# A change to a kernel

A Trainium2 kernel in Tile for eight cores. Each change is traced through the code before it is run; then its result is given, and at the end why.

## The inputs

From the reference program:

~~~python
D_MODEL = 1024
BATCH = 1
SEQ = 256
DEPTH = 1
DA_HEADS = 4
DA_HD = 64
DA_WIDTH = DA_HEADS * 2 * DA_HD
ML_HEADS = 4
ML_HD = 128
ML_WIDTH = ML_HEADS * ML_HD
CONV_W = 4
CHUNK = 64
Q_BLOCK = 128
N_GROUPS = 4
EXPERTS_PER_GROUP = 8
TOP_K = 2
D_EXPERT = 256
EPS = 1e-6
IN_SIZES = (DA_WIDTH, DA_WIDTH, DA_WIDTH,
            2 * ML_WIDTH, ML_WIDTH, ML_WIDTH,
            2 * ML_HEADS,
            D_MODEL, D_MODEL)
N_IN = sum(IN_SIZES)
kernel_name = 'hybrid_diffattn_mlstm_hmoe_adaln'
_drawn_inputs = setup_float32
def setup_float32(seed: int = 0) -> dict:
    key = jax.random.key(0)
    ks = jax.random.split(key, 32)
    L, D, G, E, F = DEPTH, D_MODEL, N_GROUPS, EXPERTS_PER_GROUP, D_EXPERT
    nrm = lambda k, shape, s: jax.random.normal(k, shape, jnp.float32) * s
    f_bias = jnp.broadcast_to(jnp.linspace(3.0, 6.0, ML_HEADS, dtype=jnp.float32), (L, ML_HEADS))
    b_if = jnp.concatenate([nrm(ks[5], (L, ML_HEADS), 0.1),
                            f_bias + nrm(ks[6], (L, ML_HEADS), 0.1)], axis=-1)
    return {
        'x': nrm(ks[0], (BATCH, SEQ, D), 1.0),
        'c': nrm(ks[1], (BATCH, D), 1.0),
        'w_ada': nrm(ks[2], (L, D, 6 * D), 0.5 * D ** -0.5),
        'b_ada': nrm(ks[3], (L, 6 * D), 0.01),
        'norm1': 1.0 + nrm(ks[4], (L, D), 0.02),
        'w_in': nrm(ks[7], (L, D, N_IN), D ** -0.5),
        'b_if': b_if,
        'conv_w': nrm(ks[8], (L, CONV_W, 2 * ML_WIDTH), CONV_W ** -0.5),
        'conv_b': nrm(ks[9], (L, 2 * ML_WIDTH), 0.01),
        'lam_q1': nrm(ks[10], (L, DA_HD), 0.1),
        'lam_k1': nrm(ks[11], (L, DA_HD), 0.1),
        'lam_q2': nrm(ks[12], (L, DA_HD), 0.1),
        'lam_k2': nrm(ks[13], (L, DA_HD), 0.1),
        'diff_norm': 1.0 + nrm(ks[14], (L, 2 * DA_HD), 0.02),
        'mlstm_norm': 1.0 + nrm(ks[15], (L, ML_HD), 0.02),
        'w_br_a': nrm(ks[16], (L, DA_WIDTH, D), DA_WIDTH ** -0.5),
        'w_br_m': nrm(ks[17], (L, ML_WIDTH, D), ML_WIDTH ** -0.5),
        'w_out': nrm(ks[18], (L, D, D), D ** -0.5),
        'norm2': 1.0 + nrm(ks[19], (L, D), 0.02),
        'w_rg': nrm(ks[20], (L, D, G), D ** -0.5),
        'b_rg': nrm(ks[21], (L, G), 0.01),
        'w_re': nrm(ks[22], (L, D, G * E), D ** -0.5),
        'b_re': nrm(ks[23], (L, G * E), 0.01),
        'w_e1': nrm(ks[24], (L, G, E, D, F), D ** -0.5),
        'w_e3': nrm(ks[25], (L, G, E, D, F), D ** -0.5),
        'w_e2': nrm(ks[26], (L, G, E, F, D), F ** -0.5),
        'norm_f': 1.0 + nrm(ks[27], (D,), 0.02),
    }
def setup_float32(seed=0):
    import zlib
    import numpy as np
    out = dict(_drawn_inputs(seed))
    spreads = {}
    factors = {'b_ada': 4.398,
     'norm1': 6.064,
     'conv_b': 64.0,
     'lam_q1': 8.0,
     'lam_q2': 4.417,
     'diff_norm': 8.0,
     'mlstm_norm': 8.0,
     'norm2': 4.487,
     'b_rg': 8.0,
     'b_re': 8.0,
     'norm_f': 9.676}
    for name, (base, spread) in spreads.items():
        noise = np.random.default_rng([zlib.crc32(name.encode()), seed]).standard_normal(out[name].shape)
        drawn = base * np.exp(spread * noise) if base else spread * noise
        out[name] = __import__('jax').numpy.asarray(drawn.astype(out[name].dtype))
    for name, factor in factors.items():
        out[name] = (out[name] * factor).astype(out[name].dtype)
    return out
def setup_inputs():
    return {k: jnp.asarray(v).astype(jnp.bfloat16) for k, v in setup_float32(0).items()}
~~~

## The kernel

This version passes the check below. Parts that the changes do not touch are left out, as marked.

~~~python
import numpy as np
import ml_dtypes
from concourse import mybir
import concourse.bass as bass
F32 = mybir.dt.float32
BF = mybir.dt.bfloat16
F16 = mybir.dt.float16
AF = mybir.ActivationFunctionType
ALU = mybir.AluOpType
AX = mybir.AxisListType
EPS = 1e-6
TAGS = {
    "w2": "A", "htf0": "B", "gt2b": "B", "htf1": "B1", "h2g": "B1", "x_sb": "C", "h2row": "K", "XT": "D", "wada1": "D",
    "eo": "E", "og_": "F", "w_g": "G", "ym": "G",  "fo": "I",
    "xo": "I", "hT": "K", "yr5": "C", "junk2": "L", "gth": "N", "sl": "N", "xg": "K", "w_head": "E",
"t1": "qk", "t2": "W", "o2": "cvx", "h2b": "Pm", "h2": "U", "x2": "raw", "xa": "og", "xs2": "og2",
    "ktmp": "Pt", "dq": "cv", "dk": "th", "sc": "qk", "pr": "W", "A": "Pm", "At": "Pt", "p1": "U",
}
CAP = 64
ALLC = ("core_a", "core_b", "hbm")
GROUPS = [list(range(8))]
def input_shard_spec():
    return {
        "w_ada": (None, ALLC, None),
        "c": (None, ALLC),
        "w_e1": (None, None, ALLC, None, None),
        "w_e3": (None, None, ALLC, None, None),
        "w_e2": (None, None, ALLC, None, None),
    }
def _core_tables():
    s = np.arange(128)
    tabs = np.zeros((8, 128, 640), np.float32)
    small = np.zeros((8, 128, 2), np.float32)
    ok = s[:, None] >= s[None, :]
    d = (s[:, None] - s[None, :]).astype(np.float32)
    for r in range(8):
        slope = 2.0 ** (-8.0 * ((r >> 1) + 1) / 4)
# ... lines 38 to 42 left out
def _static_tables():
    ident = np.eye(128)
    ones = np.ones((128, 128))
    t16 = np.tile(np.eye(16), (8, 1))
    tri = (np.arange(128)[:, None] < np.arange(128)[None, :]) * 1.0
    iota = np.tile((np.arange(4)[:, None] * 512 + 1 + np.arange(CAP)[None, :]).reshape(-1), (128, 1))
    jbase = np.tile(np.tile(np.arange(4) * 512 + 1.0, 2), (128, 1))
    a = np.concatenate([ident, ones, t16], axis=1).astype(ml_dtypes.bfloat16)
    b = np.concatenate([tri, iota, jbase], axis=1).astype(np.float16)
    return a, b
def kernel(tc, ins, outs):
    nc = tc.nc
    out = outs[0]
    V, S, P, T, SP = nc.vector, nc.scalar, nc.gpsimd, nc.tensor, nc.sync
    ET = mybir.EngineType
    tabs_t, small_t = (nc.inline_tensor(a, name=n) for a, n in zip(_core_tables(), ("tabs_t", "small_t")))
    ca_t, cb_t = (nc.inline_tensor(a, name=n) for a, n in zip(_static_tables(), ("ca_t", "cb_t")))
    def wait_for(ins_, prev):
        tc.add_manual_dep(ins_.ins, prev.ins.name, mybir.DependencyInfo(mybir.DependencyClass.Sync, mybir.DependencyReason.DATA), reason="pace")
    with tc.sbuf_pool(name="sb", bufs=1) as sb, tc.psum_pool(name="ps", bufs=8) as psp, tc.manual_schedule(engines={ET.PE, ET.Activation, ET.SP, ET.DVE}):
        def psum(dt=F32):
            return psp.tile([128, 512 if dt == F32 else 1024], dt, name="pst", tag="ps")
        def tl(shape, dt=F32, name=None):
            return sb.tile(list(shape), dt, name=name, tag=TAGS.get(name, name))
        def warm(n, cols=256):
            ps = psum()
            for _ in range(n):
                T.matmul(ps[:, 0:cols], lhsT=wz[:, 0:128], rhs=wz[:, 0:cols], start=True, stop=True)
# ... lines 71 to 94 left out
        pid = nc.partition_id()
        hh = nc.s_assert_within(pid >> 1, 0, 3, skip_runtime_bounds_check_because="partition_id() is below 8, so half of it is below 4")
        ff = pid & 1
        w_in = ins["w_in"][0].rearrange("(k p) n -> p k n", p=128)
# ... lines 99 to 101 left out
        def load(o, i, eng=SP, depth=4):
            d = eng.dma_start(out=o, in_=i)
            if len(paced) >= depth:
                wait_for(d, paced[-depth])
            paced.append(d)
            return d
        def load_head(i, k0=0, k1=8):
            load(w_head[:, k0:k1, i * 128:(i + 1) * 128], w_in[:, k0:k1, bass.ds(ff * 1536 + hh * 128 + i * 512, 128)])
# ... lines 110 to 114 left out
        V.memset(epsb[:, 1:2], -0.5)
        V.memset(epsb[:, 2:3], -float(CAP))
        def rsqrt_act(o, ss, n, tmp):
            S.activation(tmp, ss, AF.Ln, bias=epsb[0:ss.shape[0], 0:1], scale=1.0 / n)
            S.activation(o, tmp, AF.Exp, scale=-0.5)
        sc_t = tl([128, 4], F32, "sc_t")
        S.activation(sc_t[:, 0:1], c_sb[:], AF.Exp, scale=-1.0)
        V.tensor_scalar(sc_t[:, 1:2], sc_t[:, 0:1], 1.0, None, op0=ALU.add)
        V.reciprocal(sc_t[:, 2:3], sc_t[:, 1:2])
        V.tensor_tensor(sc_t[:, 3:4], c_sb[:], sc_t[:, 2:3], op=ALU.mult)
        cs2 = tl([128, 2], BF, "cs2")
        V.tensor_copy(cs2[:, 0:1], sc_t[:, 3:4])
        V.tensor_tensor(cs2[:, 1:2], sc_t[:, 3:4], cs2[:, 0:1], op=ALU.subtract)
        cf = tl([128, 272], F32, "cf")
        V.tensor_copy(cf[:], ca[:])
# ... lines 130 to 134 left out
        def mod_part(w, nb, name):
            ncol = 16 * nb
            ps = psum()
            for j in range(ncol):
                T.matmul(ps[:, 2 * j:2 * j + 2], lhsT=w[:, j * 128:(j + 1) * 128], rhs=cs2[:], start=True, stop=True)
            part = tl([128, ncol], F32, name + "_part")
            V.tensor_reduce(part[:], ps[:, 0:2 * ncol].rearrange("p (j a) -> p j a", a=2), axis=AX.X, op=ALU.add)
            return part
        def mod_rows(part, nb, name):
            ps2 = psum()
            row = tl([16, nb, 128], F32, name + "_row")
            for b in range(nb):
                T.transpose(ps2[0:16, b * 128:(b + 1) * 128], part[:, b * 16:(b + 1) * 16], identf)
            return row, V.tensor_copy(row[:].rearrange("p b f -> p (b f)"), ps2[0:16, 0:nb * 128])
        def mod_send(part, nb, name):
            row, cp = mod_rows(part, nb, name)
            rec = tl([128, nb, 128], F32, name + "_rec")
            with tc.collective(replica_groups=GROUPS, shared_outs=[rec[:]], sems=1, stream=name) as cc:
                inc = cc.remote_dma_broadcast_einops(rec[:].rearrange("p b f -> p (b f)"), row[:].rearrange("p b f -> p (b f)"), remote_sem=cc.sems[0], repeat="R q f -> S (R q) f")
                cc.wait_inc(cc.sems[0], inc, acquire=[rec[:]])
            return rec, cp
        def mod_sum(rec, nb):
            ps = psum()
            for b in range(nb):
                T.matmul(ps[:, b * 16:(b + 1) * 16], lhsT=rec[:, b, :], rhs=t16f, start=True, stop=True)
            return ps
        warm(13)
        rec1, e1_src = mod_send(mod_part(wada1, 1, "e1"), 1, "e1")
        load_head(1, 0, 4)
# ... lines 164 to 191 left out
        SP.dma_start(out=xo[:], in_=x2d.rearrange("(t s) d -> s t d", t=2)[bass.ds(pid * 16, 16), :, :])
        cb = tl([128, 128 + 4 * CAP + 8], F16, "cb")
        trib, iotab, jbase = cb[:, 0:128], cb[:, 128:128 + 4 * CAP], cb[:, 128 + 4 * CAP:]
        w_br = tl([128, 8, 1024], BF, "w_br")
        for a, n in enumerate(("w_br_a", "w_br_m")):
            src = ins[n][0].rearrange("(k p) n -> p k n", p=128)
            for k in range(4):
                load(w_br[:, 4 * a + k, :], src[:, k, :], depth=4 - a)
        w_out = tl([128, 8, 1024], BF, "w_out")
        src = ins["w_out"][0].rearrange("(k p) n -> p k n", p=128)
# ... lines 202 to 214 left out
        for t in range(2):
            V.tensor_scalar(dg[:, t, 0, :], identb, rs[:, t:t + 1], None, op0=ALU.mult)
        for t in range(2):
            V.scalar_tensor_tensor(dg[:, t, 1, :], in0=identb, scalar=rs[:, t:t + 1], in1=dg[:, t, 0, :], op0=ALU.mult, op1=ALU.subtract)
        psP = psum(BF)
        T.transpose(psP[:, 0:64], prow[0:64, :], identb[0:64, 0:64])
# ... lines 221 to 225 left out
        def htf(k):
            return htfs[k // 4][:, k % 4, :]
        xps = []
        def x_t(k2):
            ps = psum()
            xps.append(ps)
            for kk in range(2):
                k = 2 * k2 + kk
                for t in range(2):
                    for a in range(2):
                        T.matmul(ps[:, kk * 256 + t * 128:kk * 256 + (t + 1) * 128], lhsT=x_sb[:, t, k * 128:(k + 1) * 128],
                                 rhs=dg[:, t, a, :], start=(a == 0), stop=(a == 1))
        warm(20)
        m1 = mod_sum(rec1, 1)
        b1 = tl([128, 8], F32, "b1")
# ... lines 241 to 256 left out
        def proj_a(k, a):
            st = dict(stop=(k == 7 and a == 1), skip_group_check=True)
            first = k == 0 and a == 0
            for t in range(2):
                T.matmul(if_ps[t], lhsT=hT[:, a, k, t * 128:(t + 1) * 128], rhs=wif2[k], start=(first and t == 0), **st)
            T.matmul(q_ps, lhsT=w_head[:, k, 0:128], rhs=hT[:, a, k, :], start=first, **st)
            T.matmul(k_ps, lhsT=w_head[:, k, 128:256], rhs=hT[:, a, k, :], start=first, **st)
        def h_lo(k):
            (P if k in (2, 5) else V).tensor_tensor(hT[:, 1, k, :], htf(k), hT[:, 0, k, :], op=ALU.subtract)
        for k in range(8):
            src = xps[k // 2][:, (k % 2) * 256:(k % 2) * 256 + 256]
            S.activation(htf(k), src, AF.Identity, bias=b1[:, k:k + 1], scale=s1[:, k:k + 1])
            V.tensor_copy(hT[:, 0, k, :], htf(k))
            if k > 0:
# ... lines 271 to 279 left out
        rowb = tl([128, 556], F32, "rowb")
        S.copy(rowb[:, 0:512], rb1[:, 0:512])
        V.tensor_copy(rowb[:, 512:556], rb2)
        V.tensor_copy(cT[:], psP[:, 64:74])
# ... lines 284 to 288 left out
        for a in range(2):
            P.tensor_scalar(gain[:, 1 + a, :], rowb[:, a * 128:(a + 1) * 128], smallc[:, a:a + 1], None, op0=ALU.mult)
        P.tensor_tensor(gain[:, 0, :], gain[:, 1, :], gain[:, 2, :], op=ALU.add)
        proj_a(6, 1)
# ... lines 293 to 296 left out
        def projR(w, t, c0, ncol, ps, k0=0, k1=8):
            for k in range(k0, k1):
                for a in range(2):
                    T.matmul(ps, lhsT=hT[:, a, k, t * 128:(t + 1) * 128], rhs=w[:, k, c0:c0 + ncol], start=(k == 0 and a == 0), stop=(k == 7 and a == 1))
# ... lines 301 to 306 left out
        BLK = ((0, 0), (1, 0), (1, 1))
        def scores(ps, lq, rk, start=True):
            T.matmul(ps[:, 128:384], lhsT=lq[:, 128:256], rhs=rk[:, 0:256], start=start, stop=True, skip_group_check=True)
            T.matmul(ps[:, 0:128], lhsT=lq[:, 0:128], rhs=rk[:, 0:128], start=False, stop=True, skip_group_check=True)
        def transposed(mat, mt):
            tp = [psum(), psum()]
            for i in (1, 2):
                T.transpose(tp[1][:, i * 128:(i + 1) * 128], mat[:, i * 128:(i + 1) * 128], identf)
            T.transpose(tp[0][:, 0:128], mat[:, 0:128], identf)
            S.copy(mt[:, 128:384], tp[1][:, 128:384])
            V.tensor_copy(mt[:, 0:128], tp[0][:, 0:128])
        def weighted(mt, o0):
            o1 = psum()[:, 0:128]
            T.matmul(o1, lhsT=mt[:, 128:256], rhs=v_sb[:, 0, :], start=True, stop=False)
            T.matmul(o1, lhsT=mt[:, 256:384], rhs=v_sb[:, 1, :], start=False, stop=True)
            T.matmul(o0, lhsT=mt[:, 0:128], rhs=v_sb[:, 0, :], start=True, stop=True)
            return o0, o1
        gbank = psum()
        T.matmul(gbank[:, 0:1], lhsT=wz[:, 0:128], rhs=wz[:, 0:1], start=True, stop=True)
        JS = ((1, slice(128, 384)), (0, slice(0, 128)))
        def gate(t, k0, k1):
            for k in range(k0, k1):
                T.matmul(gbank[:, t * 256:(t + 1) * 256], lhsT=hf[:, k, t * 128:(t + 1) * 128], rhs=w_g[:, k, :], start=(k == 0), stop=(k == 7))
        with tc.If(ff > 0) as cmp:
            ifv = tl([128, 2, 2], F32, "ifv")
            bif = rowb[:, 548:556][:, bass.ds(hh, 2, step=4)]
            V.tensor_tensor(ifv[:], if_bank[:, 0:4].rearrange("p (t a) -> p t a", t=2), bif.unsqueeze(1).broadcast_to([128, 2, 2]), op=ALU.add)
            lf = tl([128, 4, 2], F32, "lf")
            V.scalar_tensor_tensor(lf[:, 0, :], in0=ifv[:, :, 1], scalar=-1.0, in1=ifv[:, :, 1], op0=ALU.mult, op1=ALU.min)
# ... lines 336 to 338 left out
            S.activation(lf[:, 2, :], lf[:, 1, :], AF.Ln, bias=1.0)
            S.activation(cv[:, 1, :], k_ps, AF.Identity, bias=cT[:, 9:10], scale=cT[:, 7:8])
            S.preload_act_table_set("exp_and_others")
            def tap(a, j):
                sh = 3 - j
                V.scalar_tensor_tensor(cv[:, a, sh:256], in0=(q_ps, k_ps)[a][:, 0:256 - sh], scalar=cT[:, 4 * a + j:4 * a + j + 1], in1=cv[:, a, sh:256], op0=ALU.mult, op1=ALU.add)
            vo0, vo1 = psum()[:, 0:256], psum()[:, 0:256]
            projR(w_head, 0, 256, 256, vo0, 0, 4)
            V.scalar_tensor_tensor(lf[:, 3, :], in0=ifv[:, :, 1], scalar=0.0, in1=lf[:, 2, :], op0=ALU.min, op1=ALU.subtract)
            ub = psum()
            ups, bps = ub[:, 0:384], ub[:, 384:386]
# ... lines 350 to 357 left out
            u = tl([128, 2], F32, "u")
            V.tensor_tensor(u[:], ifv[:, :, 0], bps[:, 0:2], op=ALU.subtract)
            Bm = tl([128, 2], F32, "Bm")
            V.tensor_copy(Bm[:], bps[:, 0:2])
            tap(0, 0)
            tap(1, 0)
            ubc = [u[:, t:t + 1].broadcast_to([128, 128]) for t in range(2)]
            T.matmul(ups[:, 0:128], lhsT=identb, rhs=caus, start=False, stop=False, skip_group_check=True)
            T.matmul(ups[:, 256:384], lhsT=identb, rhs=caus, start=False, stop=False, skip_group_check=True)
# ... lines 367 to 369 left out
            og = tl([128, 2, 128], F32, "og")
            S.copy(v_sb[:, 0, :], vo0[:, 0:128])
            S.activation(og[:, 0, :], vo0[:, 128:256], AF.Tanh, scale=0.5)
            th = tl([128, 2, 256], F32, "th")
            qk = tl([128, 2, 256], F32, "qk")
            for a in range(2):
                S.activation(th[:, a, :], cv[:, a, :], AF.Tanh, scale=0.5)
            mm = tl([128, 4, 2], F32, "mm")
            V.tensor_reduce(mm[:, 0, 1:2], ups[:, 128:384], axis=AX.X, op=ALU.max)
# ... lines 379 to 385 left out
            W = tl([128, 384], F32, "W")
            for J, cs in JS:
                S.activation(W[:, cs], ups[:, cs], AF.Exp, bias=mm[:, 2, J:J + 1])
            V.tensor_tensor(mm[:, 3, :], mm[:, 2, :], Bm[:], op=ALU.subtract)
            emj = tl([128, 2], F32, "emj")
            S.activation(emj[:], mm[:, 3, :], AF.Exp)
            S.copy(v_sb[:, 1, :], vo1[:, 0:128])
            den = tl([128, 4, 2], F32, "den")
            Pm = tl([128, 384], F32, "Pm")
# ... lines 395 to 398 left out
            projR(w_head, 1, 384, 128, vo1[:, 128:256], 4, 8)
            S.activation(og[:, 1, :], vo1[:, 128:256], AF.Tanh, scale=0.5)
            V.scalar_tensor_tensor(den[:, 1, :], in0=den[:, 0, :], scalar=-1.0, in1=emj[:], op0=ALU.mult, op1=ALU.max)
            V.tensor_tensor(den[:, 2, :], den[:, 1, :], den[:, 0, :], op=ALU.max)
# ... lines 403 to 411 left out
        with cmp.Else():
            dq = tl([128, 256], F32, "dq")
            S.activation(dq[:], q_ps[:, 0:256], AF.Copy, scale=0.125)
            S.preload_act_table_set("exp_and_others")
            dk = tl([128, 256], F32, "dk")
# ... lines 417 to 419 left out
            S.activation(lams[:, 2:4], lams[:, 0:2], AF.Exp)
            V.tensor_tensor(lams[:, 4:5], lams[:, 3:4], lams[:, 2:3], op=ALU.subtract)
            V.tensor_scalar(lams[:, 5:6], lams[:, 4:5], -0.2, None, op0=ALU.add)
            vs = [psum()[:, 0:128], psum()[:, 0:128]]
            sps = [psum(), psum()]
# ... lines 425 to 435 left out
            for c in range(2):
                for J, cs in JS:
                    V.tensor_reduce(dm[:, c, J:J + 1], sps[c][:, cs], axis=AX.X, op=ALU.max, negate=True)
                for J, cs in JS:
                    S.activation(pr[:, c, cs], sps[c][:, cs], AF.Exp, bias=dm[:, c, J:J + 1], accum_out=rsum[:, c, J:J + 1])
            V.tensor_scalar(rr[:, 0, :], rsum[:, 0, :], lams[:, 5:6], None, op0=ALU.mult)
            A = tl([128, 384], F32, "A")
            V.reciprocal(rr[:, 1, :], rsum[:, 1, :])
# ... lines 444 to 446 left out
            for t in range(2):
                S.copy(v_sb[:, t, :], vs[t])
            At = tl([128, 384], F32, "At")
            warm(4)
            gate(0, 0, 6)
            transposed(A, At)
# ... lines 453 to 455 left out
            gate(1, 0, 8)
            warm(20)
            for J in (1, 0):
                V.tensor_scalar(raw[:, J, :], da_o[J], rr[:, 0, J:J + 1], None, op0=ALU.mult)
        S.activation(ysq[:, 1, :], raw[:, 1, :], AF.Square, scale=128 ** -0.5, accum_out=yst[:, 0, 1:2])
        V.scalar_tensor_tensor(ysq[:, 0, :], in0=raw[:, 0, :], scalar=1.0 / 128, in1=raw[:, 0, :], op0=ALU.mult, op1=ALU.mult, accum_out=yst[:, 0, 0:1])
        V.tensor_scalar(yst[:, 1, :], yst[:, 0, :], EPS, None, op0=ALU.add)
        P.tensor_tensor(yst[:, 2, :], yst[:, 1, :], epsb[:, 1:2].broadcast_to([128, 2]), op=ALU.pow)
        ymsg = tl([128, 2, 2, 128], BF, "ymsg")
        V.tensor_tensor(y[:], raw[:], gain[:, 0, :].unsqueeze(1).broadcast_to([128, 2, 128]), op=ALU.mult)
        S.activation(ymsg[:, 1, 0, :], y[:, 1, :], AF.Copy, scale=yst[:, 2, 1:2])
        S.activation(gth[:].rearrange("p t f -> p (t f)"), gbank[:, 0:512], AF.Tanh, scale=0.5)
        V.tensor_scalar(ymsg[:, 0, 0, :], y[:, 0, :], yst[:, 2, 0:1], None, op0=ALU.mult)
        for J in range(2):
            ylo_i = V.scalar_tensor_tensor(ymsg[:, J, 1, :], in0=y[:, J, :], scalar=yst[:, 2, J:J + 1], in1=ymsg[:, J, 0, :], op0=ALU.mult, op1=ALU.subtract)
        src = ins["w_out"][0].rearrange("(k p) n -> p k n", p=128)
        for k in range(2, 8):
# ... lines 473 to 475 left out
        SP.dma_start(out=cb[:], in_=cb_t[:])
        SP.dma_start(out=gf[:], in_=ins["norm_f"].rearrange("(a f) -> a f", a=1).broadcast_to([32, 1024]))
        w_r = tl([128, 8, 36], BF, "w_r")
        load(w_r[:, :, 0:4], ins["w_rg"][0].rearrange("(k p) n -> p k n", p=128))
        load(w_r[:, :, 4:36], ins["w_re"][0].rearrange("(k p) n -> p k n", p=128))
        w13 = tl([128, 4, 2, 8, 256], BF, "w13")
        def load_w13(j, depth=4):
            for a, n in enumerate(("w_e1", "w_e3")):
                src = ins[n][0, j, 0].rearrange("(k p) f -> p k f", p=128)
                for k in range(2):
                    load(w13[:, j, a, 4 * k:4 * k + 4], src[:, 4 * k:4 * k + 4, :], depth=depth)
        for j in range(3):
            load_w13(j, 4 if j < 2 else 3)
# ... lines 489 to 505 left out
        xoT = tl([128, 8, 32], F32, "xoT")
        S.copy(xoT[:].rearrange("p k s -> p (k s)"), xop[:, 0:256])
        S.preload_act_table_set("natural_log_exp_and_others")
        warm(1)
        yps = psum(BF)
        for ab in range(4):
            T.transpose(yps[:, ab * 128:(ab + 1) * 128], yrec[:, ab * 128:(ab + 1) * 128], identb)
        yT = tl([128, 2, 2, 4, 2, 16], BF, "yT")
        V.tensor_copy(yT[:].rearrange("p t b h a q -> p (t b h a q)"), yps[:, 0:512])
        yTv = yT[:].rearrange("p t b h a q -> p a h b t q")
        gpsT = psum(F16)
        idh = tl([128, 128], F16, "idh")
        P.tensor_copy(idh[:], identb)
        bp = [psum(), psum()]
        def branch(c, a):
            for d in range(4):
                for kt in range(4):
                    T.matmul(bp[c][:, (a * 4 + d) * 64:(a * 4 + d + 1) * 64], lhsT=w_br[:, a * 4 + kt, (4 * c + d) * 128:(4 * c + d + 1) * 128], rhs=yTv[:, a, kt], start=(kt == 0), stop=(kt == 3))
        t1 = tl([128, 2, 2, 4, 32], F32, "t1")
        t2 = tl([128, 2, 2, 4, 32], F32, "t2")
        mg = tl([128, 2, 4, 32], F32, "mg")
        mT = tl([128, 8, 64], BF, "mT")
        gv = gpsT[:, 0:512].rearrange("p (t a r q) -> p a r t q", t=2, a=2, r=8)
        gT = tl([128, 2, 8, 32], F32, "gT")
        def gated(c):
            pv = bp[c][:].rearrange("p (x b s) -> p x b s", x=8, b=2)
            V.tensor_tensor(t1[:, c].rearrange("p a d s -> p (a d) s"), pv[:, :, 1, :], t2[:, c].rearrange("p a d s -> p (a d) s"), op=ALU.add)
            V.tensor_tensor(t1[:, c], t1[:, c], gT[:, :, 4 * c:4 * c + 4, :], op=ALU.mult)
            V.tensor_tensor(mg[:, c], t1[:, c, 0], t1[:, c, 1], op=ALU.add)
            V.tensor_copy(mT[:, 4 * c:4 * c + 4, 0:32], mg[:, c])
            V.tensor_tensor(mT[:, 4 * c:4 * c + 4, 32:64], mg[:, c], mT[:, 4 * c:4 * c + 4, 0:32], op=ALU.subtract)
        for ta in range(4):
            T.transpose(gpsT[:, ta * 128:(ta + 1) * 128], grec[:, ta * 128:(ta + 1) * 128], idh[:])
        branch(0, 0)
        branch(0, 1)
        branch(1, 0)
        branch(1, 1)
        for a in range(2):
            S.activation(gT[:, a].rearrange("p r (t q) -> p r t q", t=2), gv[:, a], AF.Identity, bias=1.0)
        S.copy(t2[:, 0].rearrange("p a d s -> p (a d) s"), bp[0][:].rearrange("p (x b s) -> p x b s", x=8, b=2)[:, :, 0, :])
        S.copy(t2[:, 1].rearrange("p a d s -> p (a d) s"), bp[1][:].rearrange("p (x b s) -> p x b s", x=8, b=2)[:, :, 0, :])
        m2 = mod_sum(rec2, 2)
        m2s = tl([128, 32], F32, "m2s")
        S.copy(m2s[:], m2[:, 0:32])
        P.tensor_tensor(m2s[:], m2s[:], pT[:, 16:48], op=ALU.add)
        gt1 = tl([128, 8], F32, "gt1")
        P.tensor_scalar(gt1[:], m2s[:, 0:8], 0.5, None, op0=ALU.mult)
        sh2, gt2 = m2s[:, 8:16], m2s[:, 24:32]
        gt2h = tl([128, 2, 8], BF, "gt2h")
        s2 = tl([128, 8], F32, "s2")
        P.tensor_scalar(s2[:], m2s[:, 16:24], 1.0, None, op0=ALU.add)
        P.tensor_tensor(s2[:], s2[:], pT[:, 56:64], op=ALU.mult)
        P.tensor_copy(gt2h[:, 0], gt2)
        P.tensor_tensor(gt2h[:, 1], gt2, gt2h[:, 0], op=ALU.subtract)
        gated(0)
        with tc.block():
            tc.mark_branch_hint_location("overflow", hint=0, engines=[ET.PE])
            warm(4)
        ops = [psum(), psum()]
        def outp(c):
            for dt in range(8):
                for kt in range(4 * c, 4 * c + 4):
                    T.matmul(ops[c][:, dt * 64:(dt + 1) * 64], lhsT=w_out[:, kt, dt * 128:(dt + 1) * 128], rhs=mT[:, kt, :], start=(kt == 4 * c), stop=(kt == 4 * c + 3))
        outp(0)
        gated(1)
        outp(1)
        x2 = tl([128, 8, 32], F32, "x2")
        o2 = tl([128, 2, 8, 2, 32], F32, "o2")
        def bc(t):
            return t[:].unsqueeze(2).broadcast_to([128, 8, 32])
        xa = tl([128, 8, 32], F32, "xa")
        for c in range(2):
            V.tensor_tensor(o2[:, c].rearrange("p d b s -> p d (b s)"), ops[c][:].rearrange("p (d x) -> p d x", d=8), gt1[:].unsqueeze(2).broadcast_to([128, 8, 64]), op=ALU.mult)
            V.tensor_tensor(xa[:], o2[:, c, :, 0, :], xoT[:] if c == 0 else x2[:], op=ALU.add)
            V.tensor_tensor(x2[:], o2[:, c, :, 1, :], xa[:], op=ALU.add)
        sq = tl([128, 8, 32], F32, "sq")
        S.activation(sq[:], x2[:], AF.Square)
        xs2 = tl([128, 8, 32], F32, "xs2")
        V.tensor_tensor(xs2[:], x2[:], bc(s2), op=ALU.mult)
        sqr = tl([128, 32], F32, "sqr")
        V.tensor_reduce(sqr[:], sq[:].rearrange("p k s -> p s k"), axis=AX.X, op=ALU.add)
        warm(10)
        warm(30, 32)
        ssp = psum()
        T.matmul(ssp[:, 0:32], lhsT=onesf, rhs=sqr[:], start=True, stop=True)
        r2 = tl([128, 2, 32], F32, "r2")
        rsqrt_act(r2[:, 0, :], ssp[:, 0:32], 1024, r2[:, 1, :])
        h2 = tl([128, 8, 32], F32, "h2")
        V.tensor_tensor(xs2[:], xs2[:], r2[:, 0, :].unsqueeze(1).broadcast_to([128, 8, 32]), op=ALU.mult)
        h2b = tl([128, 2, 8, 32], BF, "h2b")
        V.tensor_tensor(h2[:], xs2[:], bc(sh2), op=ALU.add)
        V.tensor_copy(h2b[:, 0], h2[:])
        V.tensor_tensor(h2b[:, 1], h2[:], h2b[:, 0], op=ALU.subtract)
        hps = psum(BF)
        h2row = tl([32, 1024], BF, "h2row")
        for k in range(8):
            T.transpose(hps[0:32, k * 128:(k + 1) * 128], h2b[:, 0, k, :], identb)
        S.copy(h2row[:], hps[0:32, :])
        lps = psum()
        for a in range(2):
            for k in range(8):
                T.matmul(lps[0:32, 0:36], lhsT=h2b[:, a, k, :], rhs=w_r[:, k, :], start=(a == 0 and k == 0), stop=(a == 1 and k == 7))
        L = tl([32, 36], F32, "L")
        V.tensor_tensor(L[:], lps[0:32, 0:36], rowb[0:32, 512:548], op=ALU.add)
        gmx = tl([32, 1], F32, "gmx")
        V.tensor_reduce(gmx[:], L[:, 0:4], axis=AX.X, op=ALU.max)
        pen = tl([32, 4], F32, "pen")
        V.tensor_scalar(pen[:], L[:, 0:4], gmx[:, 0:1], -1e30, op0=ALU.is_lt, op1=ALU.mult)
        gsub = tl([32, 4], F32, "gsub")
        V.tensor_scalar(gsub[:], L[:, 0:4], gmx[:, 0:1], None, op0=ALU.subtract)
        gexp = tl([32, 4], F32, "gexp")
        gs = tl([32, 5], F32, "gs")
        S.activation(gexp[:], gsub[:], AF.Exp, accum_out=gs[:, 2:3])
        em = tl([32, 32], F32, "em")
        V.tensor_tensor(em[:].rearrange("p (g e) -> p g e", g=4), L[:, 4:36].rearrange("p (g e) -> p g e", g=4), pen[:].unsqueeze(2).broadcast_to([32, 4, 8]), op=ALU.add)
        top = tl([32, 8], F32, "top")
        V.max(out=top[:], in_=em[:])
        es = tl([32, 32], F32, "es")
        V.tensor_tensor(gs[:, 0:1], top[:, 1:2], top[:, 0:1], op=ALU.subtract)
        V.tensor_scalar(es[:], em[:], top[:, 0:1], None, op0=ALU.subtract)
        ex = tl([32, 32], F32, "ex")
        S.activation(gs[:, 1:2], gs[:, 0:1], AF.Exp)
        S.activation(ex[:], es[:], AF.Exp)
        S.preload_act_table_set("silu_and_others")
        sl2 = tl([32, 32], F32, "sl2")
        V.scalar_tensor_tensor(gs[:, 3:4], in0=gs[:, 1:2], scalar=1.0, in1=gs[:, 2:3], op0=ALU.add, op1=ALU.mult)
        V.reciprocal(gs[:, 4:5], gs[:, 3:4])
        V.tensor_scalar(sl2[:], em[:], top[:, 1:2], gs[:, 4:5], op0=ALU.is_ge, op1=ALU.mult)
        grow = tl([32, 32], F32, "grow")
        grow_i = V.tensor_tensor(grow[:], ex[:], sl2[:], op=ALU.mult)
        h2g = tl([128, 2, 1024], BF, "h2g")
        for t in range(2):
            with tc.collective(replica_groups=GROUPS, shared_outs=[h2g[:, t, :]], sems=1, stream="e4h%d" % t) as cc:
                inc = cc.remote_dma_broadcast_einops(h2g[:, t, :], h2row[16 * t:16 * t + 16, :], remote_sem=cc.sems[0], repeat="R q f -> S (R q) f")
                cc.wait_inc(cc.sems[0], inc, acquire=[h2g[:, t, :]])
        w2 = tl([128, 4, 2, 1024], BF, "w2")
        for j in range(4):
            src = ins["w_e2"][0, j, 0].rearrange("(k p) d -> p k d", p=128)
            for k in range(2):
                load(w2[:, j, k], src[:, k, :])
                if j == 0:
                    wait_for(paced[-1], grow_i)
            if j == 1:
                load_w13(3)
        gall = tl([128, 2, 32], F32, "gall")
        with tc.collective(replica_groups=GROUPS, shared_outs=[gall[:]], sems=1, stream="e4g") as cc:
            inc = sum(cc.remote_dma_broadcast_einops(gall[:, t, :], grow[16 * t:16 * t + 16, :], remote_sem=cc.sems[0], repeat="R q f -> S (R q) f") for t in range(2))
            cc.wait_inc(cc.sems[0], inc, acquire=[gall[:]])
        gt2b = tl([128, 1024], F32, "gt2b")
        for dh in range(2):
            gp = psum()
            for k in range(4):
                for a in range(2):
                    T.matmul(gp[:, k * 128:(k + 1) * 128], lhsT=gt2h[:, a, 4 * dh + k:4 * dh + k + 1].broadcast_to([128, 128]), rhs=identb, start=(a == 0), stop=(a == 1))
            S.copy(gt2b[:, dh * 512:(dh + 1) * 512], gp[:])
        pps = psum()
        cps = psum()
        T.matmul(pps[:, 0:8], lhsT=oneh[:], rhs=jbase[0:1, :], start=True, stop=False, skip_group_check=True)
        x2b = tl([128, 8, 32], BF, "x2b")
        P.tensor_copy(x2b[:], x2[:])
        warm(2)
        yp = {}
        for t in range(2):
            for dh in range(2):
                yp[t, dh] = psum()
                for i in range(2):
                    T.matmul(yp[t, dh][:, i * 256:(i + 1) * 256], lhsT=wz[:, 0:128], rhs=wz[:], start=(i == 0), stop=False, skip_group_check=True)
        gmine = gall[:].rearrange("p t (j e) -> p (t j) e", e=8)[:, :, bass.ds(pid, 1)].rearrange("p x o -> p (x o)")
        M4 = tl([128, 8], BF, "M4")
        V.tensor_scalar(M4[:], gmine, 0.0, None, op0=ALU.is_gt)
        T.matmul(pps[:, 0:4], lhsT=trib, rhs=M4[:, 0:4], start=False, stop=False, skip_group_check=True)
        T.matmul(pps[:, 4:8], lhsT=onesb, rhs=M4[:, 0:4], start=False, stop=False, skip_group_check=True)
        T.matmul(pps[:, 4:8], lhsT=trib, rhs=M4[:, 4:8], start=False, stop=True, skip_group_check=True)
        for t in range(2):
            T.matmul(cps[:, 0:4], lhsT=onesb, rhs=M4[:, 4 * t:4 * t + 4], start=(t == 0), stop=(t == 1))
        warm(4)
        over = tl([1, 6], F32, "over")
        S.activation(over[:, 0:4], cps[0:1, 0:4], AF.Relu, bias=epsb[0:1, 2:3], accum_out=over[:, 4:5])
        gsum = tl([128, 2], F32, "gsum")
        V.tensor_reduce(gsum[:], gmine.rearrange("p (t j) -> p t j", t=2), axis=AX.X, op=ALU.add)
        pos = tl([128, 2, 4], F32, "pos")
        slot = tl([128, 2], F32, "slot")
        for t in range(2):
            V.scalar_tensor_tensor(pos[:, t, :], in0=pps[:, t * 4:t * 4 + 4], scalar=1.0, in1=M4[:, t * 4:t * 4 + 4], op0=ALU.mult, op1=ALU.mult, accum_out=slot[:, t:t + 1])
        NS = 4 * CAP
        XT = tl([128, 8, NS], BF, "XT")
        GT = tl([128, 2, 2, 128], BF, "GT")
        def mask(slot, m):
            for t in range(2):
                V.tensor_scalar(m[:, t, :], iotab, slot[:, t:t + 1], None, op0=ALU.is_equal)
        def mask_g(slot, m):
            for t in range(2):
                V.tensor_scalar(m[:, t, :], iotab, slot[:, t:t + 1], gsum[:, t:t + 1], op0=ALU.is_equal, op1=ALU.mult)
        def gather(Sm):
            for k2 in range(4):
                gp = psum()
                for kk in range(2):
                    k = 2 * k2 + kk
                    for t in range(2):
                        T.matmul(gp[:, kk * NS:(kk + 1) * NS], lhsT=h2g[:, t, k * 128:(k + 1) * 128], rhs=Sm[:, t, :], start=(t == 0), stop=(t == 1))
                dst = XT[:, 2 * k2:2 * k2 + 2, :].rearrange("p k s -> p (k s)")
                if k2 % 2 == 1:
                    V.tensor_copy(dst, gp[:])
                else:
                    S.copy(dst, gp[:])
        def gates_t(SG):
            ps = psum(BF)
            for pr_ in range(2):
                for t in range(2):
                    T.transpose(ps[:, (pr_ * 2 + t) * 128:(pr_ * 2 + t + 1) * 128], SG[:, t, pr_ * 128:(pr_ + 1) * 128], identb)
            return ps
        hid = tl([128, 4, 2, CAP], BF, "hid")
        sl = tl([128, 4, 2, CAP], F32, "sl")
        eo = tl([128, 2, 1024], BF, "eo")
        ym = tl([128, 2, 2, 512], BF, "ym")
        def ffn1(j, hid_):
            fp = psum()
            for k in range(8):
                for w in range(2):
                    for f in range(2):
                        T.matmul(fp[:, (w * 2 + f) * CAP:(w * 2 + f + 1) * CAP], lhsT=w13[:, j, w, k, f * 128:(f + 1) * 128], rhs=XT[:, k, j * CAP:(j + 1) * CAP], start=(k == 0 and w == 0 and f == 0), stop=(k == 7), skip_group_check=True)
            S.activation(sl[:, j].rearrange("p f s -> p (f s)"), fp[:, 0:2 * CAP], AF.Silu)
            V.tensor_tensor(hid_[:, j].rearrange("p f s -> p (f s)"), sl[:, j].rearrange("p f s -> p (f s)"), fp[:, 2 * CAP:4 * CAP], op=ALU.mult)
        def ffn2(pr_, dh, hid_, eo_):
            op = psum()
            for f in range(2):
                for jj in range(2):
                    j = pr_ * 2 + jj
                    T.matmul(op[jj * 64:(jj + 1) * 64, :], lhsT=hid_[:, j, f, :], rhs=w2[:, j, f, dh * 512:(dh + 1) * 512], start=(f == 0), stop=(f == 1), skip_group_check=True)
            if dh == 0:
                V.tensor_tensor(eo_[:, 0:512], op[:], gt2b[:, 0:512], op=ALU.mult)
            else:
                S.copy(eo_[:, 512:1024], op[:])
        def scat(t, dh, pr_, gt_, eo_, stop=False):
            T.matmul(yp[t, dh][:], lhsT=gt_[:, pr_, t, :], rhs=eo_[:, dh * 512:(dh + 1) * 512], start=False, stop=stop, skip_group_check=True)
        def overflow():
            over_g = tl([128, 2, 8], F32, "over_g")
            V.tensor_tensor(over_g[:, 0, :], pos[:].rearrange("p t j -> p (t j)"), jbase, op=ALU.subtract)
            V.scalar_tensor_tensor(over_g[:, 1, :], in0=over_g[:, 0, :], scalar=float(CAP), in1=gmine, op0=ALU.is_ge, op1=ALU.mult)
            for t in range(2):
                tp = psum(BF)
                for k in range(8):
                    T.transpose(tp[:, k * 128:(k + 1) * 128], h2g[:, t, k * 128:(k + 1) * 128], identb)
                V.tensor_copy(XT[:, :, t * 128:(t + 1) * 128], tp[:].rearrange("p (k s) -> p k s", k=8))
            hd = hid[:].rearrange("p j f s -> p (j f s)")
            slf = sl[:].rearrange("p j f s -> p (j f s)")
            sums = [psum(), psum()]
            for j in range(4):
                tp = psum(BF)
                for t in range(2):
                    fp = psum()
                    for k in range(8):
                        T.matmul(fp[:], lhsT=XT[:, k, t * 128:(t + 1) * 128], rhs=w13[:, j, :, k, :], start=(k == 0), stop=(k == 7))
                    S.activation(slf[:, 0:256], fp[:, 0:256], AF.Silu)
                    V.scalar_tensor_tensor(hd[:, 0:256], in0=fp[:, 256:512], scalar=over_g[:, 1, 4 * t + j:4 * t + j + 1], in1=slf[:, 0:256], op0=ALU.mult, op1=ALU.mult)
                    for f in range(2):
                        T.transpose(tp[:, (2 * t + f) * 128:(2 * t + f + 1) * 128], hd[:, f * 128:(f + 1) * 128], identb)
                ht = ym[:, 0].rearrange("p t f -> p (t f)")
                V.tensor_copy(ht[:, 0:512], tp[:, 0:512])
                for t in range(2):
                    for f in range(2):
                        for dh, o in ((0, sums[t]), (1, yp[t, 1])):
                            T.matmul(o[:], lhsT=ht[:, (2 * t + f) * 128:(2 * t + f + 1) * 128], rhs=w2[:, j, f, dh * 512:(dh + 1) * 512], start=(dh == 0 and j == 0 and f == 0), stop=(dh == 0 and j == 3 and f == 1), skip_group_check=True)
            for t in range(2):
                V.tensor_tensor(eo[:, 0, t * 512:(t + 1) * 512], sums[t][:], gt2b[:, 0:512], op=ALU.mult)
                T.matmul(yp[t, 0][:], lhsT=identb, rhs=eo[:, 0, t * 512:(t + 1) * 512], start=False, stop=False, skip_group_check=True)
        Sm = tl([128, 2, NS], BF, "Sm")
        SG = tl([128, 2, NS], BF, "SG")
        mask(slot, Sm)
        any_over = nc.values_load(over[0:1, 4:5].bitcast(mybir.dt.int32), min_val=0, max_val=0x7F000000, skip_runtime_bounds_check_because="the bits of a float of 0 or more")
        with tc.If(any_over > 0, preferred_fallthrough_block=True, label="overflow"):
            overflow()
        gather(Sm)
        mask_g(slot, SG)
        ffn1(0, hid)
        gtps = gates_t(SG)
        S.copy(GT[:].rearrange("p a t s -> p (a t s)"), gtps[:, 0:512])
        ffn1(1, hid)
        ffn1(2, hid)
        ffn2(0, 0, hid, eo[:, 0])
        ffn2(0, 1, hid, eo[:, 0])
        ffn1(3, hid)
        for t in range(2):
            for dh in range(2):
                scat(t, dh, 0, GT, eo[:, 0])
        ffn2(1, 0, hid, eo[:, 1])
        ffn2(1, 1, hid, eo[:, 1])
        for dh in range(2):
            for t in range(2):
                scat(t, dh, 1, GT, eo[:, 1], stop=True)
                if dh == 0:
                    S.copy(ym[:, 0, t, :], yp[t, dh][:])
                else:
                    V.tensor_tensor(ym[:, 1, t, :], yp[t, dh][:], gt2b[:, 512:1024], op=ALU.mult)
        yr5 = tl([128, 2, 2, 512], BF, "yr5")
        fs = tl([32, 4], F32, "fs")
        xg = tl([32, 1024], BF, "xg")
        fo = tl([32, 1024], BF, "fo")
        x3 = []
        def gain_f(dh):
            V.tensor_tensor(xg[:, dh * 512:(dh + 1) * 512], x3[dh], gf[:, dh * 512:(dh + 1) * 512], op=ALU.mult)
        for dh in range(2):
            x3.append(psum()[0:32, :])
            for k in range(4):
                T.matmul(x3[dh][:, k * 128:(k + 1) * 128], lhsT=x2b[:, 4 * dh + k, :], rhs=identb, start=(k == 0), stop=False, skip_group_check=True)
        warm(12)
        for dh in range(2):
            with tc.collective(replica_groups=GROUPS, shared_outs=[yr5[:, dh]], sems=1, stream="e5%d" % dh) as cc:
                inc = cc.remote_dma_broadcast_einops(yr5[:, dh].rearrange("p t f -> p (t f)"), ym[:, dh].rearrange("p t f -> p (t f)"), remote_sem=cc.sems[0], rearrange="R (S q) f -> S (R q) f")
                cc.wait_inc(cc.sems[0], inc, acquire=[yr5[:, dh]])
            for t in range(2):
                T.matmul(x3[dh], lhsT=t32[:, t, :], rhs=yr5[:, dh, t, :], start=False, stop=(t == 1), skip_group_check=True)
            S.activation(junk[0:32, dh * 512:(dh + 1) * 512], x3[dh], AF.Square, scale=1.0 / 32, accum_out=fs[:, dh:dh + 1])
            if dh == 0:
                gain_f(0)
        V.scalar_tensor_tensor(fs[:, 2:3], in0=fs[:, 0:1], scalar=EPS, in1=fs[:, 1:2], op0=ALU.add, op1=ALU.add)
        P.tensor_tensor(fs[:, 3:4], fs[:, 2:3], epsb[0:32, 1:2], op=ALU.pow)
        gain_f(1)
        S.activation(fo[:, 0:256], xg[:, 0:256], AF.Copy, scale=fs[:, 3:4])
        V.tensor_scalar(fo[:, 256:1024], xg[:, 256:1024], fs[:, 3:4], None, op0=ALU.mult)
        og_ = tl([128, 2, 1024], BF, "og_")
        ov_ = out[0].rearrange("(t p) d -> t p d", p=128)
        for t in range(2):
            with tc.collective(replica_groups=GROUPS, shared_outs=[og_[:, t, :]], sems=1, stream="e6%d" % t) as cc:
                inc = cc.remote_dma_broadcast_einops(og_[:, t, :], fo[16 * t:16 * t + 16, :], remote_sem=cc.sems[0], repeat="R q f -> S (R q) f")
                cc.wait_inc(cc.sems[0], inc, acquire=[og_[:, t, :]])
            SP.dma_start(out=ov_[t], in_=og_[:, t, :])
~~~

## The check

Each version is built for the chip and then run in the instruction-level simulator with its race detector on. The run must end, and the outputs must be finite and agree with the reference within bounds. A version can fail by a data race, a semaphore race, a deadlock, NaN or inf, wrong values, a read of memory that it has not written, or a refusal by the build. The simulator fills memory that was never written with NaN and refuses most reads of bytes that still belong to an earlier tile. Tile gives a tile its slot at its first write; tiles of one tag take their slots in the order in which the code first writes them, while other ready work may be reordered; a deadlock over slots is found when the kernel is built.

## Change 1, to the kernel above

~~~diff
--- before.py
+++ after.py
@@ -663,7 +663,7 @@
         T.matmul(pps[:, 0:8], lhsT=oneh[:], rhs=jbase[0:1, :], start=True, stop=False, skip_group_check=True)
         x2b = tl([128, 8, 32], BF, "x2b")
         P.tensor_copy(x2b[:], x2[:])
-        warm(2)
+        warm(9)
         yp = {}
         for t in range(2):
             for dh in range(2):
@@ -739,46 +739,50 @@
         def scat(t, dh, pr_, gt_, eo_, stop=False):
             T.matmul(yp[t, dh][:], lhsT=gt_[:, pr_, t, :], rhs=eo_[:, dh * 512:(dh + 1) * 512], start=False, stop=stop, skip_group_check=True)
         def overflow():
-            over_g = tl([128, 2, 8], F32, "over_g")
-            V.tensor_tensor(over_g[:, 0, :], pos[:].rearrange("p t j -> p (t j)"), jbase, op=ALU.subtract)
-            V.scalar_tensor_tensor(over_g[:, 1, :], in0=over_g[:, 0, :], scalar=float(CAP), in1=gmine, op0=ALU.is_ge, op1=ALU.mult)
+            og_ = tl([128, 3, 2, 4], F32, "over_g")
+            P.tensor_tensor(og_[:, 0], pos[:], jbase.rearrange("p (t j) -> p t j", t=2), op=ALU.subtract)
+            P.tensor_scalar(og_[:, 1], og_[:, 0], float(CAP), None, op0=ALU.is_ge)
+            P.tensor_tensor(og_[:, 2], og_[:, 1], gsum[:].unsqueeze(2).broadcast_to([128, 2, 4]), op=ALU.mult)
+            xa_ = w_br[:, 0:2, :].rearrange("p a (k s) -> p (a k) s", s=256)
             for t in range(2):
                 tp = psum(BF)
                 for k in range(8):
                     T.transpose(tp[:, k * 128:(k + 1) * 128], h2g[:, t, k * 128:(k + 1) * 128], identb)
-                V.tensor_copy(XT[:, :, t * 128:(t + 1) * 128], tp[:].rearrange("p (k s) -> p k s", k=8))
+                S.copy(xa_[:, :, t * 128:(t + 1) * 128], tp[:].rearrange("p (k s) -> p k s", k=8))
             hd = hid[:].rearrange("p j f s -> p (j f s)")
             slf = sl[:].rearrange("p j f s -> p (j f s)")
+            ht = ym[:, 0].rearrange("p t f -> p (t f)")
             sums = [psum(), psum()]
             for j in range(4):
                 tp = psum(BF)
                 for t in range(2):
                     fp = psum()
                     for k in range(8):
-                        T.matmul(fp[:], lhsT=XT[:, k, t * 128:(t + 1) * 128], rhs=w13[:, j, :, k, :], start=(k == 0), stop=(k == 7))
+                        T.matmul(fp[:], lhsT=xa_[:, k, t * 128:(t + 1) * 128], rhs=w13[:, j, :, k, :], start=(k == 0), stop=(k == 7))
                     S.activation(slf[:, 0:256], fp[:, 0:256], AF.Silu)
-                    V.scalar_tensor_tensor(hd[:, 0:256], in0=fp[:, 256:512], scalar=over_g[:, 1, 4 * t + j:4 * t + j + 1], in1=slf[:, 0:256], op0=ALU.mult, op1=ALU.mult)
+                    S.activation(slf[:, 256:512], fp[:, 256:512], AF.Copy, scale=og_[:, 2, t, j:j + 1])
+                    P.tensor_tensor(hd[:, 0:256], slf[:, 0:256], slf[:, 256:512], op=ALU.mult)
                     for f in range(2):
                         T.transpose(tp[:, (2 * t + f) * 128:(2 * t + f + 1) * 128], hd[:, f * 128:(f + 1) * 128], identb)
-                ht = ym[:, 0].rearrange("p t f -> p (t f)")
-                V.tensor_copy(ht[:, 0:512], tp[:, 0:512])
+                S.copy(ht[:, 0:512], tp[:, 0:512])
                 for t in range(2):
                     for f in range(2):
                         for dh, o in ((0, sums[t]), (1, yp[t, 1])):
                             T.matmul(o[:], lhsT=ht[:, (2 * t + f) * 128:(2 * t + f + 1) * 128], rhs=w2[:, j, f, dh * 512:(dh + 1) * 512], start=(dh == 0 and j == 0 and f == 0), stop=(dh == 0 and j == 3 and f == 1), skip_group_check=True)
             for t in range(2):
-                V.tensor_tensor(eo[:, 0, t * 512:(t + 1) * 512], sums[t][:], gt2b[:, 0:512], op=ALU.mult)
+                S.copy(slf, sums[t][:])
+                P.tensor_tensor(eo[:, 0, t * 512:(t + 1) * 512], slf, gt2b[:, 0:512], op=ALU.mult)
                 T.matmul(yp[t, 0][:], lhsT=identb, rhs=eo[:, 0, t * 512:(t + 1) * 512], start=False, stop=False, skip_group_check=True)
         Sm = tl([128, 2, NS], BF, "Sm")
         SG = tl([128, 2, NS], BF, "SG")
         mask(slot, Sm)
-        any_over = nc.values_load(over[0:1, 4:5].bitcast(mybir.dt.int32), min_val=0, max_val=0x7F000000, skip_runtime_bounds_check_because="the bits of a float of 0 or more")
+        mask_g(slot, SG)
+        gather(Sm)
+        gtps = gates_t(SG)
+        any_over = nc.values_load(over[0:1, 4:5].bitcast(mybir.dt.int32), min_val=0, max_val=0x7F000000, skip_runtime_bounds_check_because="the bits of a float of 0 or more", engines=[ET.PE, ET.Activation, ET.Pool])
         with tc.If(any_over > 0, preferred_fallthrough_block=True, label="overflow"):
             overflow()
-        gather(Sm)
-        mask_g(slot, SG)
         ffn1(0, hid)
-        gtps = gates_t(SG)
         S.copy(GT[:].rearrange("p a t s -> p (a t s)"), gtps[:, 0:512])
         ffn1(1, hid)
         ffn1(2, hid)
~~~

### Trace

1. The hunks, in order.
 - Hunk 1: `warm(2)` becomes `warm(9)`: more dummy matmuls into one PSUM tile of tag "ps", columns 0:256.
 - Hunk 2a: in `overflow()`, `over_g` (DVE, [128,2,8]) becomes `og_` ([128,3,2,4] F32, name and tag "over_g") computed on Pool from `pos`, `jbase`, `gsum`.
 - Hunk 2b: the transposed tokens go to `xa_`, a view of `w_br[:, 0:2, :]`, instead of `XT`; the copy moves to ScalarE.
 - Hunk 2c: the gating becomes a ScalarE Copy with scale into `slf[:, 256:512]` and a Pool multiply; `ht` moves up and is copied by ScalarE; `sums` go through `slf` to Pool.
 - Hunk 2d: `mask_g`, `gather`, `gates_t` move before the `If`; `values_load` gets `engines=[PE, Activation, Pool]`; `gtps` now lives across the `If`.

2. `warm(9)`. `warm` takes one `psum()` and writes columns 0:256 n times with start and stop true, reading `wz`. The number of tiles is still one, so the order of first writes within the tag is unchanged. The writes are on one engine, in order, into one tile. This closes.

3. Who needs the branch? The `If` body now must hold only PE, ScalarE and Pool instructions, since the register is loaded on those three.
 - Pool: `P.tensor_tensor(og_[:, 0]...)`, `P.tensor_scalar`, `P.tensor_tensor(og_[:, 2]...)`, `P.tensor_tensor(hd...)`, `P.tensor_tensor(eo...)`.
 - ScalarE: `S.copy(xa_...)`, two `S.activation`, `S.copy(ht...)`, `S.copy(slf, sums...)`.
 - PE: transposes and matmuls.
 No `V.` and no `SP.` is left in the body. An engine outside the list has no instruction to branch around, so it needs no value. Semaphores raised inside a skipped block are a matter for Tile, which treats an `If` as one discrete unit. No printed line shows a fault there.

4. Pool operands. Does any of them touch PSUM, which the Trainium skill's PSUM page forbids for GpSimd? `pos` is `tl`, SBUF; `jbase` is a slice of `cb`, SBUF F16; `gsum` SBUF; `slf`, `hd`, `gt2b`, `eo` are SBUF. The PSUM reads `fp` and `sums` are on ScalarE. Closed.
 Shapes: `pos[:]` is [128,2,4]; `jbase` is `cb[:, 128+256:]`, 8 columns, rearranged to [128,2,4]; `og_[:, 0]` is [128,2,4]. `gsum` unsqueezed is [128,2,1], broadcast to [128,2,4]. All agree. Mixed F32 and F16 inputs were in the earlier DVE line; these elementwise operations on Pool are computed in fp32, and `P.tensor_scalar` with `mult` is used elsewhere; `is_ge` is an ordinary compare.

5. Is `og_` equal to `over_g` in value? Earlier: (pos − jbase ≥ 64) × gmine. Now the factor is `gsum[t]`, the sum over j of `gmine` for token half t. A token has its two experts within one group: `pen` removes every other group by −1e30, so `gmine`, which takes expert `pid` of each group j, is nonzero for at most one j. For that j, gsum equals gmine.
 For the other j, M4 is 0, so `pos` is pps × 0 = 0, and 0 − jbase is −1 or lower, so `is_ge` gives 0. For j with M4 = 1, `jbase` is j·512+1, and pos − jbase is the rank. Equal. A tie of two groups at `gmx` would let two j be nonzero, which is not expected of these draws; `mask_g` already uses `gsum` the same way.

6. `xa_`: `w_br[:, 0:2, :]` is [128,2,1024] BF, rearranged "p a (k s) -> p (a k) s" with s=256 to [128,8,256]. 2·1024/256 = 8, and grouping a and k is contiguous because row a is 1024 = 4·256. `xa_[:, :, t*128:(t+1)*128]` is [128,8,128].
 The source `tp[:].rearrange("p (k s) -> p k s", k=8)` is [128,8,128] in BF PSUM. Read legal, ScalarE may read any dtype.
 Does `w_br` still own its bytes? Its tag is `TAGS.get("w_br","w_br")` and no TAGS value is "w_br". No printed later tile takes that name. A hidden line could, but names map to tags by the table only, and no other name maps there. `w_br` was loaded by the `load` lines and last read by `branch(1, 1)`; the write by ScalarE follows those PE reads, and Tile tracks WAR. The inner name `xa_` shadows nothing.

7. `slf`: `sl` is [128,4,2,64] F32, 512 columns, so `slf[:, 256:512]` exists. The Silu writes 0:256, the Copy writes 256:512; `hd[:, 0:256]` is the product on Pool. `hid` and `sl` are written later in `ffn1`, after the block. Two rounds per j: for t=1 the Silu overwrites columns 0:256 after Pool has read them, a cross-engine WAR that Tile orders inside the block. `S.copy(slf, sums[t][:])` is 512 by 512.
 Scale `og_[:, 2, t, j:j+1]` is [128,1] F32 SBUF, legal for an ACTIVATE. Does Copy stay in the loaded set? `silu_and_others` was preloaded, and the ScalarE page says copy is in every set as filler.

8. The first write of tile slots. `sl` has tag "N" together with `gth`; `ym` tag "G"; `eo` tag "E"; `XT` tag "D"; `hid` its own. The order of first writes within a tag changes only if a tile moves before another of the same tag. `XT` is now first written by `gather` rather than by overflow, both after `wada1`. Tag "D" has no other later tile printed.
 `ym` was first written in the block as `ht`, still so. `SG` own tag.
 Is `og_` the local name a clash with the outer `og_ = tl([128, 2, 1024], BF, "og_")`? Inside `overflow` it is a local variable; its tile name "over_g" is explicit, so the tag is "over_g", not "F". Size is 24 floats, 96 B, against 64 B: growth of 32 B.

9. PSUM slots: `bufs=8`, one tag "ps". Which are alive at the `If`? `yp` holds four, from their zeroing matmuls to the final scat. `x3` comes later. `pps` and `cps` are last read before the block by `pos` and `over[..]`: in the old text likewise. So far 4 held. Now `gtps`, written by `gates_t` before the `If` and read by `S.copy(GT...)` after `ffn1(0)`, is alive across it: 5 held.
 In the block: `tp` for transposes (two in turn), then `sums` gets two: 7 held. Then in the j loop, `tp = psum(BF)` and `fp = psum()`: 9 tiles alive at once. When is each slot taken? At first write.

10. The count by hand. `sums[t]` are first written by the matmuls with `dh == 0 and j == 0 and f == 0`, after j=0's `fp` and `tp`. Trip j=0: 5 held, `fp` for t=0 (6), `tp` first written by its transposes (7, with `fp` released after the Copy reads it); `fp` for t=1 reaches 7 with `tp`; then `ht` copy frees `tp` (5). `sums[0]`, `sums[1]` written: 7 held.
 Trip j=1: `fp` t=0 takes the 8th slot. It is read by Silu and Copy; then released: 7. `tp` transposes take the 8th: 8 held. For t=1, `fp` needs a slot: held are `yp` four, `gtps`, `sums` two, `tp`, which is 8 of 8. Its matmuls `T.matmul(fp[:], lhsT=xa_...)` need a free one.

11. What could free one? `tp` is released only after `S.copy(ht[:, 0:512], tp[:, 0:512])`, which reads columns 256:512 written by t=1's transposes, which read `hd`, made from t=1's `fp`. `sums` are released after j=3. `yp` is released at the end. `gtps` is released by `S.copy(GT...)`, which is after the `If` in ScalarE's order, and the `If` is a unit that outside instructions cannot enter; moreover PE and ScalarE are in `manual_schedule`, so the copy cannot go ahead of the block.
 Thus `fp` for j=1, t=1 waits on `tp`, whose release waits on `fp`. Before the change `gtps` was allocated after the block, so the same point held 4+2+1 = 7 and `fp` took the eighth. That agrees with the passing code.

12. Is the count of `yp` right? `yp[t, dh] = psum()` for t, dh in 2×2, zeroed with start, then `scat` writes and `yp[t,dh]` read at the end: four, each one full bank ([128,512] F32 is 2 KiB). A [128,1024] BF `tp` or `gtps` is also one 2 KiB bank. `gtps` is written by `T.transpose` before the block, so its slot is taken there. Eight banks is the whole of PSUM by the Trainium skill's PSUM page. The cycle stands, regardless of whether the branch is ever taken, since slots are assigned at build.

13. The rest. `gather` uses `gp` four times, each released by its copy; `mask_g` before needs `gsum`, already written. `XT` is not touched by the block any more, so the early gather is safe in value. `GT` is copied after `ffn1(0)` as before.

14. Forecast. Values, operands and views close. The finding is the PSUM slots: four `yp`, `gtps`, two `sums` and `tp` fill all 8 when the ninth, `fp` for j=1 t=1, is first written, and none can be freed before it. The build should find this slot cycle.

Verdict before the run: it deadlocks (chance of passing: 4 in 100).

### Result

The version deadlocked.

~~~text
concourse.bass_interp.DeadlockException: Deadlock detected!
Tile pst_1299 (needed by I-1294, BassTileConditionalBlock from kernel.py::783) is waiting for a slot of tag 'ps' of pool 'ps' (bufs=8); only 5 of that tag's slots are held (by pst_1216, pst_1219, pst_1222, pst_1225, pst_1284), but this control-flow block can't start until as many are free as its body uses.
If the tiles on a line above must be live at the same time, raise bufs= for their tag or give some of them another tag.
Core 0, ins I-1480, InstMatmult from kernel.py::726 deadlocked waiting for instruction I-1294, BassTileConditionalBlock from kernel.py::783 to start in instruction I-1480
Core 0, ins I-1480, InstMatmult from kernel.py::726 deadlocked waiting for instruction I-1451, InstMatmult from kernel.py::761 to start in instruction I-1480
Core 0, ins I-1481, InstMatmult from kernel.py::726 deadlocked waiting for instruction I-1451, InstMatmult from kernel.py::761 to start in instruction I-1481
Core 0, ins I-1481, InstMatmult from kernel.py::726 deadlocked waiting for instruction I-1480, InstMatmult from kernel.py::726 to start in instruction I-1481
Core 0, ins I-1482, InstMatmult from kernel.py::726 deadlocked waiting for instruction I-1481, InstMatmult from kernel.py::726 to start in instruction I-1482
Core 0, ins I-1483, InstMatmult from kernel.py::726 deadlocked waiting for instruction I-1482, InstMatmult from /op
~~~

## Trying a fix

Steps 9 to 12 found it: `pst_1216`, `pst_1219`, `pst_1222`, `pst_1225` are `yp`, `pst_1284` is `gtps`. The block needs four free slots at its start and finds three. Copying `gtps` into `GT` before the `If` frees the fourth and keeps the early transposes.

~~~diff
--- before.py
+++ after.py
@@ -780,9 +780,9 @@
         gather(Sm)
         gtps = gates_t(SG)
+        S.copy(GT[:].rearrange("p a t s -> p (a t s)"), gtps[:, 0:512])
         any_over = nc.values_load(over[0:1, 4:5].bitcast(mybir.dt.int32), min_val=0, max_val=0x7F000000, skip_runtime_bounds_check_because="the bits of a float of 0 or more", engines=[ET.PE, ET.Activation, ET.Pool])
         with tc.If(any_over > 0, preferred_fallthrough_block=True, label="overflow"):
             overflow()
         ffn1(0, hid)
-        S.copy(GT[:].rearrange("p a t s -> p (a t s)"), gtps[:, 0:512])
         ffn1(1, hid)
         ffn1(2, hid)
~~~

At the `If` only the four `yp` tiles stay held, and at its peak the body has four more live at once: two `sums`, one `tp`, one `fp`, so 8 of 8, as in the passing kernel. `GT` has its own tag and the body never touches it. The remaining risk is a fault hidden by the deadlock, in the three-engine branch or the views of `w_br` and `slf`; the trace closed those on the printed lines. Chance of passing: 88 in 100.

The patched version passed the check.

The pass confirms that releasing `gtps` before the `If` removes the deadlock; the patched version was not run on a chip. The patch cures the fault for the check. It gives up the late place of the `GT` copy, which now stands on ScalarE ahead of `values_load` and `ffn1(0, hid)`. Moving `gates_t(SG)` behind the `If` would also free the slot. No run shows whether the overflow body was executed.

## Why change 1 failed

The deciding rule is the message's: a control-flow block "can't start until as many are free as its body uses". It is applied to the block as a unit, before any of its tiles is written. What protected these lines before the change was their order: `gtps = gates_t(SG)` stood after the `If`, so only the four `yp` tiles were held at entry and the body's demand of four fitted exactly.

On a chip. The build stops while the instructions are being ordered, so no program exists and nothing reaches a chip.

The trace in hindsight. The forecast was right. Steps 9 to 12 decided it with their count of nine tiles for eight slots.

Step 10 is false in "(7, with `fp` released after the Copy reads it)": five held plus `tp` is 6. The later peak is unaffected.

Step 14 is false in placing the stall when "`fp` for j=1 t=1, is first written": the message has I-1294, the block itself, unable to start with 5 slots held. Step 11 is false in the same way in "Thus `fp` for j=1, t=1 waits on `tp`": nothing in the body has begun. The total is the same.

Step 6 allows for a hidden later user of `w_br`, but every line after `branch(1, 1)` is printed and none takes its tag. The patched version keeps the Pool and ScalarE rewrite of `overflow()`, so the pass settles the doubts over its build. Its values are settled only if the branch was taken, which no result shows.

To carry over. When a tile's first write moves ahead of an `If` whose body takes the same tag, count the slots still free at entry and compare them with those the body uses beyond the ones that its own tiles already hold (here the four `yp`), since the block can't start until as many are free; a tile freed only after the block counts as held for the whole body.
